# A change to a kernel

A Trainium2 kernel in Tile. Each change is traced through the code before it is run; then its result is given, and at the end why.

## The inputs

From the reference program:

~~~python
D_MODEL = 1024
BATCH = 1
SEQ = 512
DEPTH = 1
EPS = 1e-6
POOL_WINDOWS = (2, 4, 8, 16)
POOL_GROUPS = 4
POOL_WIDTH = D_MODEL // 2
POOL_GROUP_DIM = POOL_WIDTH // POOL_GROUPS
DN_HEADS = 8
DN_HEAD_DIM = 128
DN_WIDTH = DN_HEADS * DN_HEAD_DIM
CONV_WIDTH = 4
CHUNK = 64
PEER_HEADS = 8
N_KEYS = 128
N_EXPERTS = N_KEYS * N_KEYS
PEER_TOPK = 16
PEER_HALF = 128
PEER_QUERY_DIM = 2 * PEER_HALF
PEER_BLOCK = 64
SPLIT_POINTS = (
    POOL_WIDTH,
    POOL_WIDTH + 3 * DN_WIDTH,
    POOL_WIDTH + 4 * DN_WIDTH,
    POOL_WIDTH + 4 * DN_WIDTH + DN_HEADS,
    POOL_WIDTH + 4 * DN_WIDTH + 2 * DN_HEADS,
    POOL_WIDTH + 4 * DN_WIDTH + 2 * DN_HEADS + D_MODEL,
)
IN_COLS = POOL_WIDTH + 4 * DN_WIDTH + 2 * DN_HEADS + 2 * D_MODEL
SSD_HEADS = 16
SSD_HEAD_DIM = 64
SSD_INNER = SSD_HEADS * SSD_HEAD_DIM
SSD_GROUPS = 2
SSD_STATE = 128
SSD_CONV = 4
SSD_SCAN_CHUNK = CHUNK
CONV_DIM = SSD_INNER + 2 * SSD_GROUPS * SSD_STATE
SB_HEADS = 16
SB_HEAD_DIM = 64
SB_BLOCK = 128
def setup_inputs(seed=0):
    out = dict(first_inputs(seed))
    for name, value in second_inputs(seed + 1).items():
        if name != "x":
            out[name + "_2"] = value
    return out
def setup_inputs(seed=0):
    import zlib
    import numpy as np
    out = dict(_drawn_inputs(seed))
    spreads = {}
    factors = {'b_gate_2': 8.0, 'conv_b_2': 3.309}
    for name, (base, spread) in spreads.items():
        noise = np.random.default_rng([zlib.crc32(name.encode()), seed]).standard_normal(out[name].shape)
        drawn = base * np.exp(spread * noise) if base else spread * noise
        out[name] = __import__('jax').numpy.asarray(drawn.astype(out[name].dtype))
    for name, factor in factors.items():
        out[name] = (out[name] * factor).astype(out[name].dtype)
    return out
~~~

## The kernel

This version passes the check below. Parts that the changes do not touch are left out, as marked.

~~~python
from collections import deque
from contextlib import ExitStack
from itertools import zip_longest
import numpy as np
import concourse.bass as bass
import concourse.tile as tile
from concourse import mybir
F32 = mybir.dt.float32
F32R = mybir.dt.float32r
F16 = mybir.dt.float16
BF = mybir.dt.bfloat16
I32 = mybir.dt.int32
U32 = mybir.dt.uint32
AF = mybir.ActivationFunctionType
OP = mybir.AluOpType
AX = mybir.AxisListType
PSUM = bass.MemoryType.PSUM
# ... lines 18 to 20 left out
S, D = 512, 1024
NT = 4
# ... lines 23 to 32 left out
class Engine:
    def __init__(self, k, i, eng, per_elem):
        self.k, self.i, self.eng, self.per_elem, self.last = k, i, eng, per_elem, []
    def __getattr__(self, name):
        f = getattr(self.eng, name)
        if name == "dma_start" or not callable(f):
            return f
        def call(*args, **kw):
# ... lines 41 to 43 left out
            named = [(i == 0 and "out" not in kw, v) for i, v in enumerate(args)]
            named += [(key in ("out", "accum_out"), v) for key, v in kw.items()]
            for out, ap in named:
# ... lines 47 to 49 left out
                if ap.name in self.last and not out:
                    chained = 0.125
                by, end = k.ready.get(ap.name, (None, 0.0))
                if by != self.i:
                    start = max(start, end)
                if out:
                    outs.append(ap.name)
            cost = 0.07 + 0.065 * ("accum_out" in kw) + chained + n * self.per_elem
            self.last = outs
            k.done[self.i] = end = max(k.done[self.i], k.t, start) + cost
            for name in outs:
                k.ready[name] = self.i, end + 0.1
            return f(*args, **kw)
        return call
class Core:
    def __init__(self, k, nc):
        self.nc = nc
        self.vector, self.scalar = Engine(k, 0, nc.vector, 0.00106), Engine(k, 1, nc.scalar, 0.0009)
    def __getattr__(self, name):
        return getattr(self.nc, name)
class K:
    def __init__(self, tc, ctx, a, plan=None):
        self.tc, self.ctx, self.a = tc, ctx, a
        self.done, self.ready, self.counting, self.forced = [0.0, 0.0], {}, True, False
        self.nc = Core(self, tc.nc)
        self.n = 0
        self.plan, self.rec, self.late_low = plan, [], None
# ... lines 77 to 85 stand in the diff
    def dump(self, name, ap):
        if name in self.a:
            self.nc.sync.dma_start(out=self.a[name], in_=ap)
    def spawn(self, gen, delay=0.0, slack=1.5):
        task = [gen, self.t + delay, slack]
        self.bg.append(task)
        return task
    def when(self, t):
        while self.t < t and not self.forced:
            yield t - self.t
    def dve(self, lat=0.2):
        return self.when(self.done[0] + lat)
    def act(self, lat=0.2):
        return self.when(self.done[1] + lat)
    def step(self, task):
        try:
            d = next(task[0])
        except StopIteration:
            self.bg.remove(task)
            return False
        task[1] = max(task[1], self.t - task[2]) + d
        return True
    def pump(self):
        if self.nest:
            return
        self.nest = True
        for task in list(self.bg):
# ... lines 113 to 115 left out
    def drain(self, task):
        nested, self.nest = self.nest, True
        forced, self.forced = self.forced, self.forced or nested
        while task in self.bg:
            if task[1] > self.t and not nested:
                self.t = task[1]
                for o in list(self.bg):
                    if o is not task:
# ... lines 124 to 139 left out
    def tr(self, ps, src, ident):
        self.nc.tensor.transpose(ps, src, ident)
        self.t += 0.11
        self.ready[ps.name] = None, self.t + 0.2
    @staticmethod
    def all(steps):
        for _ in steps:
            pass
    def rsqrt(self, pool, out, v, tag):
        self.all(self.rsqrt_steps(pool, out, v, tag))
# ... lines 150 to 160 left out
    def normed(self, v, pairs, two):
# ... lines 162 to 166 left out
        for k, (dst, src) in enumerate(pairs):
            if two and k % 2:
                self.nc.scalar.activation(dst, src, AF.Copy, scale=rs[:, k:k + 1])
            else:
                self.nc.vector.tensor_scalar(dst, src, rs[:, k:k + 1], None, op0=OP.mult)
# ... lines 172 to 177 left out
    def split(self, src, hi, lo, scale=None):
        nc = self.nc
        if scale is None:
            nc.scalar.copy(hi, src)
            nc.vector.tensor_tensor(lo, src, hi.bitcast(F32), OP.subtract)
        else:
            nc.scalar.activation(hi, src, AF.Copy if isinstance(scale, float) else AF.Identity, scale=scale)
            nc.vector.scalar_tensor_tensor(out=lo, in0=src, scalar=scale, in1=hi.bitcast(F32),
                                           op0=OP.mult, op1=OP.subtract)
    def fetch(self, i):
        if self.plan is None or i in self.fetched or i >= len(self.plan) or not self.raws:
            return
        name, idx = self.plan[i]
        src = self.a[name][idx]
        raw = self.raws.popleft()
        if len(src.shape) == 3:
            src = src.rearrange("p c w -> p (c w)")
        self.nc.sync.dma_start(out=raw, in_=src)
        self.fetched[i] = raw
    def part(self, i):
        if i in self.parted:
            return
        self.parted.add(i)
        if self.plan is not None:
            if i < len(self.plan):
                self.emit_part(i)
            return
        self.done[1] = max(self.done[1], self.t) + 0.07 + 1024 * self.nc.scalar.per_elem
        if self.l_dve(i):
            self.done[0] = max(self.done[0], self.t, self.done[1] + 0.1) + 0.07 + 1024 * self.nc.vector.per_elem
# ... lines 208 to 215 stand in the diff
        self.nc.scalar.copy(h, raw)
        eng = self.nc.vector if self.l_dve(i) else self.nc.gpsimd
        low = lambda: eng.tensor_tensor(l, raw, h.bitcast(F32), OP.subtract)
        low() if self.late_low is None else self.late_low.append(low)
        self.parts[i] = (h, l)
        self.fetched[i] = None
        if self.more or any(raw is r for r in self.raw2):
            self.raws.append(raw)
    def ahead(self, part=True):
        if part:
            self.part(self.cur + 1)
        if self.plan is not None:
            for k in range(self.cur + 2, self.cur + 8):
                self.fetch(k)
    def slab(self, name, *idx):
        i = self.cur
        self.cur += 1
        self.rec.append((name, idx))
        assert self.plan is None or self.plan[i] == (name, idx)
        self.part(i)
        if self.plan is None:
            self.plan, self.counting = self.rec, False
            self.emit_part(i)
            self.plan, self.counting = None, True
        h, l = self.parts.pop(i)
        src = self.a[name][idx]
        if len(src.shape) == 3:
            c = src.shape[1]
            return h.rearrange("p (c w) -> p c w", c=c), l.rearrange("p (c w) -> p c w", c=c)
        return h, l
    def mm3(self, ps, terms, mid=None):
# ... lines 247 to 256 left out
    def proj_feat(self, name, idxs, act, consume, bufs=2, mid=None):
# ... lines 258 to 261 left out
        if self.pending:
# ... lines 263 to 265 left out
            pss = [self.pmm.tile([128, 512], F32, name=self.nm("pf"), tag=tag[0], bufs=tag[1]) for _ in first]
            lag = (2, lag)
            tok = lambda x, half: x.rearrange("p (n t) -> p n t", n=NT)[:, half[0]:half[1] + 1:half[1] - half[0], :]
            for s in range(16 + lag[1]):
                if s == max(lag[1] - 4, 1):
                    hl.append(self.slab(name, first[1]))
                    self.cur -= 1
                if s == 10 and self.spare:
                    self.part(self.cur + 1)
                if s == 8:
                    self.all(self.prep.pop(0))
                if s < 16:
                    feat(s % 8, halves[s // 8])
                for jj in range(2):
                    k = s - lag[jj]
                    if 0 <= k < 16:
                        h, l = hl[jj]
                        c, half = k % 8, halves[k // 8]
                        for n, (x, y) in enumerate(((l, ah), (h, al), (h, ah))):
                            self.mm(tok(pss[jj], half), x[:, c, :], tok(y[:, c, :], half), start=(k == 0 and n == 0),
                                    stop=(k == 15 and n == 2), skip_group_check=True)
                    if k == 15:
                        self.ahead()
                        self.cur += 1 - jj
                        consume(jj, pss[jj])
                if s and self.prep and next(self.prep[0], self) is self:
                    self.prep.pop(0) if s > 8 else None
            while self.prep:
                self.all(self.prep.pop(0))
        for i in idxs:
            h, l = self.slab(name, i)
            kc, w = h.shape[1], h.shape[2]
            for jj in range(w // 128):
                ps = self.pmm.tile([128, 512], F32, name=self.nm("pf"), tag="mm", bufs=bufs)
# ... lines 300 to 305 left out
    def proj_tok(self, name, i, act, consume, tag=("mm", 2), last=False):
        ah, al = act
        per = 1 if last else 2
        pst = [self.pmm.tile([128, per, 256], F32, name=self.nm("pt"), tag=tag[0], bufs=tag[1])
               for _ in range(NT // per)]
        hl = {}
        order = [(hf, t) for hf in range(2) for t in range(NT)]
        if last:
            order.insert(6, order.pop(3))
        for hf, t in order:
            if hf not in hl:
                hl[hf] = self.slab(name, i, hf)
                if last and hf:
                    self.cur -= 1
            h, l = hl[hf]
            sl = slice(t * 128, t * 128 + 128)
            for c in range(4):
                lh, ll = ah[:, 4 * hf + c, sl], al[:, 4 * hf + c, sl]
                for n, (x, y) in enumerate(((ll, h), (lh, l), (lh, h))):
                    self.mm(pst[t // per][:, t % per, :], x, y[:, c, :],
                            start=(hf == 0 and c == 0 and n == 0 and t % per == 0),
                            stop=(hf == 1 and c == 3 and n == 2 and t % per == per - 1),
                            skip_group_check=True)
            self.pump()
            if t == NT - 1:
                self.ahead(not last or hf == 0)
                if last and hf == 0:
                    self.cur += 1
            if hf == 1 and t % per == per - 1:
# ... lines 335 to 346 stand in the diff
        self.nc.vector.scalar_tensor_tensor(out=dst, in0=dst, scalar=1.0, in1=ps, op0=OP.add, op1=OP.mult)
    def softplus(self, pool, out, x, tag):
        nc = self.nc
        shp = list(x.shape)
        def T():
            return pool.tile(shp, F32, name=self.nm("sp"), tag=tag + str(T.k), bufs=1)
        T.k = 0
        ab = T(); T.k = 1
        e = T(); T.k = 2
        s = T(); T.k = 3
        s2 = T(); T.k = 4
        q = T()
        nc.scalar.activation(ab, x, AF.Abs)
        nc.scalar.activation(e, ab, AF.Exp, scale=-1.0)
        nc.vector.tensor_scalar(s, e, 2.0, None, op0=OP.add)
        nc.vector.reciprocal(s, s)
        nc.vector.tensor_tensor(s, s, e, OP.mult)
        nc.vector.tensor_tensor(s2, s, s, OP.mult)
        nc.vector.tensor_scalar(q, s2, 2.0 / 15, 2.0 / 13, op0=OP.mult, op1=OP.add)
        for k in (11, 9, 7, 5, 3, 1):
            nc.vector.tensor_tensor(q, q, s2, OP.mult)
            nc.vector.tensor_scalar(q, q, 2.0 / k, None, op0=OP.add)
        nc.vector.tensor_tensor(q, q, s, OP.mult)
        nc.vector.scalar_tensor_tensor(out=out, in0=x, scalar=0.0, in1=q, op0=OP.max, op1=OP.add)
    def consts(self):
        nc, a = self.nc, self.a
        self.ctx.enter_context(self.tc.manual_schedule())
        cp = self.ctx.enter_context(self.tc.tile_pool(name="consts", bufs=1))
        self.cp = cp
        self.ident = cp.tile([128, 128], F32, name="ident")
        self.vec = cp.tile([128, V_N], F32, name="vec")
        self.wp = self.ctx.enter_context(self.tc.tile_pool(name="weights", bufs=1))
# ... lines 379 to 382 left out
        self.big = self.ctx.enter_context(self.tc.tile_pool(name="big", bufs=1))
    def more_consts(self):
# ... lines 385 to 396 left out
        nc.vector.tensor_copy(self.identb, self.ident)
        yield
        self.pick = cp.tile([128, 16], F32R, name="pick")
        nc.vector.tensor_tensor(self.pick, self.ident[:, 0:16], self.ident[:, 32:48], OP.add)
        self.fold = cp.tile([128, 16], F32, name="fold")
        nc.vector.tensor_tensor(self.fold, self.ident[:, 0:16], self.ident[:, 16:32], OP.add)
# ... lines 403 to 409 left out
    def block1(self):
        with self.tc.tile_pool(name="block1sm", bufs=1) as self.sm:
            self.block1_()
    def block1_(self):
        nc, a, tc = self.nc, self.a, self.tc
        vec = self.vec
        with ExitStack() as ctx:
            big = self.big
            self.pmm = ctx.enter_context(tc.tile_pool(name="b1ps", bufs=1, space=PSUM))
# ... lines 419 to 425 left out
            def norm(t0):
                for t in (t0, t0 + 1):
                    nc.sync.dma_start(out=x_t[:, t, :], in_=a["x"][t * 128:(t + 1) * 128, :])
                    if t == 0:
                        nc.sync.dma_start(out=self.ident, in_=a["c_ident"])
# ... lines 431 to 440 left out
            def narrow_cols():
# ... lines 442 to 445 left out
                self.split(ws, whl[:, :, 0:16], whl[:, :, 16:32])
# ... lines 447 to 453 left out
            self.late_low = []
            self.part(0)
            self.prep = [second, self.more_consts(), narrow_cols()]
            self.all(first)
            for low in self.late_low:
                low()
            self.late_low = None
# ... lines 461 to 465 left out
            def ba():
                pba = self.pmm.tile([128, NT, 16], F32, name="pba", tag="sc", bufs=4)
# ... lines 468 to 482 left out
            def gate_b(i):
# ... lines 484 to 489 left out
                def put_g(j, ps):
                    nc.scalar.activation(sg, ps, AF.Tanh, scale=0.5)
# ... lines 492 to 502 left out
            for i in range(8):
                gate_b(i)
                if i % 2:
                    self.split(zs[:, i // 2, :], of0[:, 0, i // 2, :], of0[:, 1, i // 2, :])
            self.drain(bg1)
            of1 = big_tile("of1", F32R, "F").rearrange("p (k h) t -> p k h t", k=2)
            for h in range(4):
                self.split(zs[:, 4 + h, :], of1[:, 0, h, :], of1[:, 1, h, :])
# ... lines 511 to 514 left out
            for i in range(8):
                def put_y(j, ps, i=i):
# ... lines 517 to 519 left out
                    self.split(merged[:, i, :], mh[:, i, :], ml[:, i, :], 0.5)
# ... lines 521 to 526 left out
            def put_h(i):
                def f(t, ps):
# ... lines 529 to 540 left out
                    elif i == 3 and t == 2:
                        self.part(self.cur + 1)
                        self.all(self.prep[0])
                return f
            for i in range(4):
                self.proj_tok("w_mix_t", i, (mh, ml), put_h(i), tag=(("mm", 2), ("sc", 4))[i % 2], last=(i == 3))
            self.dump("d_h", h_out)
            self.h, self.hn = h_out, hn
    def narrow(self, xn, whl, out, bufs):
        xnh, xnl = xn
        ps = self.pmm.tile([128, 512], F32, name=self.nm("pn"), tag="sc", bufs=bufs)
# ... lines 552 to 559 left out
    def decay_rates(self, pba, narrow):
# ... lines 561 to 564 left out
        nc.scalar.activation(beta, pba[:, :, 0:8], AF.Exp, scale=-1.0)
# ... lines 566 to 582 left out
        pg = self.pmm.tile([128, 2, NT * H1], F32, name="pg", tag="sc", bufs=4)
# ... lines 584 to 586 left out
        nc.scalar.activation(ng, pg[:, 0, :], AF.Copy, scale=-1.0)
# ... lines 588 to 599 left out
    def conv(self, f, ps, base, nf, out, bias=None):
        nc, vec = self.nc, self.vec
        self.convs = [task for task in self.convs if task in self.bg]
        while len(self.convs) > (1 if len(out.shape) == 2 else 3):
            self.drain(self.convs.pop(0))
        cw = lambda j: vec[:, base + j * nf + f:base + j * nf + f + 1]
        y = self.wk.tile([128, 512], F32, name=self.nm("cy"), tag="cy", bufs=5)
        nc.scalar.activation(y, ps, AF.Identity, scale=cw(3), **({} if bias is None else dict(bias=bias)))
# ... lines 608 to 613 left out
        def silu():
            yield from self.dve(0.1)
            nc.scalar.activation(out, y, AF.Tanh, scale=0.5)
# ... lines 617 to 620 left out
    def pool_in(self, xn):
# ... lines 622 to 627 left out
        def pool(gi, xa):
# ... lines 629 to 648 left out
            py = self.pmm.tile([128, 512], F32, name=self.nm("py"), tag="tp", bufs=2)
            self.mm(py, pw[:, gi, :], p, start=True, stop=True)
            self.split(py, yh[:, gi, :], yl[:, gi, :], vec[:, V_PS + gi:V_PS + gi + 1])
# ... lines 652 to 657 left out
    def pool_up(self, xn, merged, blocks):
        nc, wk = self.nc, self.wk
        yh, yl = self.yhl
        for i in blocks:
            sg = wk.tile([128, 528], F32, name=self.nm("sga"), tag="sg", bufs=4)[:, :512]
            def put_g(j, ps, sg=sg):
                nc.scalar.activation(sg, ps, AF.Tanh, scale=0.5)
# ... lines 665 to 671 left out
            for k, sgk in ((i - 1, sg0), (i, sg)):
                ps = self.pmm.tile([128, 512], F32, name=self.nm("pf"), tag="mm", bufs=2)
# ... lines 674 to 689 left out
    def delta_qk(self, gi, g, xn, first, bg):
# ... lines 691 to 695 left out
        def late(hh, j, silu):
            yield from silu
            pk = self.pmm.tile([128, NT, 128], F32, name=self.nm("pk"), tag="tp", bufs=2)
            for n in range(NT):
                self.tr(pk[:, n, :], qk[:, hh, n, j, :], self.ident)
# ... lines 701 to 736 left out
    def delta_v(self, gi, g, xn):
# ... lines 738 to 740 left out
        def late(hh, vt, silu):
# ... lines 742 to 744 left out
            pv = self.pmm.tile([128, NT, 128], F32, name=self.nm("pv"), tag="tp", bufs=2)
            for n in range(NT):
                self.tr(pv[:, n, :], vt[:, n * 128:(n + 1) * 128], self.ident)
# ... lines 748 to 754 left out
    def delta_bg(self, gi, g, zs):
# ... lines 756 to 764 left out
        for hh in range(HG):
            h = h0 + hh
            pd = self.pmm.tile([128, NT, 128], F32, name=self.nm("pd"), tag="sc", bufs=4)
# ... lines 768 to 774 left out
        for hh in range(HG):
            DT = DTs[hh]
            for n2 in range(2):
                pp = self.pmm.tile([128, 2, 2, 128], F32, name=self.nm("pp"), tag="sc", bufs=4)
# ... lines 779 to 830 left out
        pz = self.pmm.tile([128, NU, 32], F32, name=self.nm("pz"), tag="sc", bufs=4)
        pz2 = self.pmm.tile([128, NU, 32], F32, name=self.nm("pz"), tag="sc", bufs=4)
# ... lines 833 to 840 left out
        pz = self.pmm.tile([128, NU, 32], F32, name=self.nm("pz"), tag="sc", bufs=4)
        pz2 = self.pmm.tile([128, NU, 32], F32, name=self.nm("pz"), tag="sc", bufs=4)
# ... lines 843 to 847 left out
        nc.scalar.activation(Uu[0:32, :, 32:64], pz[0:32], AF.Copy, scale=-1.0)
        nc.scalar.activation(Uu[64:96, :, 96:128], pz2[64:96], AF.Copy, scale=-1.0)
# ... lines 850 to 852 left out
        for u8 in range(2):
            us = slice(8 * u8, 8 * u8 + 8)
            pt = self.pmm.tile([64, 8, 64], F32, name=self.nm("pt64"), tag="sc", bufs=4)
            for u in range(8):
                self.tr(pt[:, u, :], Uu[0:64, 8 * u8 + u, 0:64], self.ident[0:64, 0:64])
# ... lines 858 to 860 left out
        for u8 in range(2):
            us = slice(8 * u8, 8 * u8 + 8)
            pz = self.pmm.tile([128, 8, 64], F32, name=self.nm("pz64"), tag="sc", bufs=4)
# ... lines 864 to 870 left out
        for u8 in range(2):
            us = slice(8 * u8, 8 * u8 + 8)
            pz = self.pmm.tile([64, 8, 64], F32, name=self.nm("pw64"), tag="sc", bufs=4)
# ... lines 874 to 878 left out
            nc.scalar.activation(Uu[0:64, us, 64:128], pz, AF.Copy, scale=-1.0)
# ... lines 880 to 885 left out
        for n in range(NT):
            bank = lambda s, n=n: self.pmm.tile([128, HG, 128], F32, name=self.nm(s), tag="sc", bufs=4)
# ... lines 888 to 953 left out
        for hh in range(HG):
            yield from self.when(made[hh])
            ps = self.pmm.tile([128, 512], F32, name=self.nm("tpo"), tag="sc", bufs=4)
            for t in range(NT):
                self.tr(ps[:, t * 128:(t + 1) * 128], vs[:, t, hh, :], self.ident)
# ... lines 959 to 961 left out
    def peer(self):
        with self.tc.tile_pool(name="peersm", bufs=1) as self.sm:
            self.peer_()
    def peer_(self):
        nc, a, tc, sm, big = self.nc, self.a, self.tc, self.sm, self.big
        h = self.h
        NE = 128
        ND = S - 128
        with ExitStack() as ctx:
# ... lines 971 to 973 left out
            Ad = dr.tile([NE // 4, 128, 4, ND], F32, name="Ad")
            pmain = ctx.enter_context(tc.tile_pool(name="pps", bufs=1, space=PSUM))
            self.pmm = pmain
# ... lines 977 to 979 left out
            wf = big.tile([128, D], F32, name="wf", tag="A")
            nc.sync.dma_start(out=wf, in_=a["brow"][:, B_FFN:B_FFN + D].to_broadcast([128, D]))
# ... lines 982 to 989 left out
            hnh = big.tile([128, 8, 512], F32R, name="hnh", tag="F")
            hnl = big.tile([128, 8, 512], F32R, name="hnl", tag="G")
            self.pending = self.feat(hn, hnh, hnl, lambda c: self.vec[:, V_FFN + c:V_FFN + c + 1],
# ... lines 993 to 1031 left out
            def put_q(j, ps):
                if j == 0:
                    nc.vector.tensor_tensor(hn[:, 0, :], hn[:, 0, :], wf, OP.mult)
# ... lines 1035 to 1038 left out
                if j % 2 == 0:
                    k = (j // 2) % 6
                    pair = qh[:, k] if k < 4 else wk.tile([128, 2, 512], F32, name=self.nm("q"), tag="o12", bufs=2)
                    qs.extend((pair[:, 0], pair[:, 1]))
                nc.scalar.copy(qs[j], ps)
                made.append(self.done[1] + 0.2)
            self.l_dve = lambda i: False
            sel = self.spawn(selects())
            self.proj_feat("w_q_t", range(16), (hnh, hnl), put_q)
            def chain():
                while sel in self.bg:
                    yield 1.0
                self.l_dve = lambda i: True
# ... lines 1052 to 1055 left out
            def down(i):
                wh, wl = self.slab("down_t", i)
                ps = pmain.tile([128, 512], F32, name=self.nm("pa"), tag="mm", bufs=2)
                self.mm3(ps[:, :ND], [(wh[:, c, :], wl[:, c, :], hnh[:, c, 128:], hnl[:, c, 128:])
# ... lines 1060 to 1072 left out
            while routing in self.bg and n0 <= NE - 4:
# ... lines 1074 to 1077 left out
            ar = big.tile([128, 2, 4, ND], F32, name="ar", tag="D")
            gr = big.tile([128, 2, ND // 32, 4, 32], F32, name="gr", tag="H")
            def load_g(dst, ib):
                nc.sync.dma_start(out=dst, in_=Gd[:, :, 4 * ib:4 * ib + 4, :].rearrange("b j i t -> j b i t"))
            def load_s(ib):
                if 4 * ib < n0:
                    nc.sync.dma_start(out=ar[:, ib % 2], in_=Ad[ib])
                    load_g(gr[:, ib % 2], ib)
            def weigh(act, g):
                b4 = lambda t_: t_.rearrange("p n (b t) -> p b n t", t=32)
                w = wk.tile([128, 2, ND], F32, name=self.nm("wr"), tag="pr", bufs=1)
                whl = wk.tile([128, 2, 2, ND], F32R, name=self.nm("whl"), tag="st", bufs=2)
                nc.vector.tensor_tensor(b4(w), b4(act), g, OP.mult)
                nc.scalar.copy(whl[:, 0], w)
                nc.vector.tensor_tensor(whl[:, 1], w, whl[:, 0].bitcast(F32), OP.subtract)
                return [(whl[:, 0, k], whl[:, 1, k]) for k in range(2)]
            self.nup = 0
            def up(*items, then=None):
                hl = [self.slab("up_t", i) for i, _ in items]
                n = len(items)
                for t in range(3):
                    sl = slice(t * 128, t * 128 + 128)
                    for j, (_, (wh, wl)) in enumerate(items):
                        uh, ul = hl[j]
                        for k, (l, r) in enumerate(((wh, uh), (wh, ul), (wl, uh))):
                            for f in range(2):
                                self.mm(ys[t][:, f, :], l[:, sl], r[:, f * 512:(f + 1) * 512],
# ... lines 1105 to 1111 stand in the diff
                if self.nup == NE - 11:
# ... lines 1113 to 1123 stand in the diff
                if n0 < NE:
                    stage(load)
                else:
                    load()
                ib += 1
            ctx2.close()
            py = ctx.enter_context(tc.tile_pool(name="pps2", bufs=1, space=PSUM))
            ys = [py.tile([128, 2, 512], F32, name=f"y{t}") for t in range(1, NT)]
            self.pace = (NE * 18 * 512 / 2400 - self.pace2) / (256 - self.ngather)
            def pair(i):
                r = weigh(ar[:, (i // 4) % 2, i % 4:i % 4 + 2, :], gr[:, (i // 4) % 2, :, i % 4:i % 4 + 2, :])
                if i % 4 == 2:
# ... lines 1136 to 1166 stand in the diff
        for src, tmp, vo, io in rows:
            nc.vector.max(out=vo[:, 0:8], in_=src)
        for src, tmp, vo, io in rows:
            nc.vector.max_index(out=io[:, 0:8], in_max=vo[:, 0:8], in_values=src)
        for src, tmp, vo, io in rows:
            nc.vector.match_replace(out=tmp, in_to_replace=vo[:, 0:8], in_values=src, imm_value=-3e38)
        for src, tmp, vo, io in rows:
            nc.vector.max(out=vo[:, 8:16], in_=tmp)
        for src, tmp, vo, io in rows:
            nc.vector.max_index(out=io[:, 8:16], in_max=vo[:, 8:16], in_values=tmp)
    def route(self, t, hs=slice(0, H1)):
        nc, wk = self.nc, self.wk
        W = lambda n, shp, dt=F32, b=1: wk.tile(shp, dt, name=self.nm(n), tag=n, bufs=b)
        nh = hs.stop - hs.start
        v, ix = self.rv[:, t, :, hs], self.rix[:, t, :, hs]
        cand = W("cand", [128, H1, NCAND])[:, hs]
        x, y = v[:, 0], v[:, 1]
        for a0, n, nb in ((0, 1, 16), (1, 2, 8), (3, 2, 4), (5, 3, 2), (8, 8, 1)):
            sh4 = [128, nh, n, nb]
            o = STARTS[a0]
            nc.vector.tensor_tensor(cand[:, :, o:o + n * nb].rearrange("p h (a b) -> p h a b", b=nb),
                                    x[:, :, a0:a0 + n, None].to_broadcast(sh4), y[:, :, None, 0:nb].to_broadcast(sh4), OP.add)
        z = self.ixz[:, hs]
        for f in range(2):
            nc.vector.tensor_copy(z[:, :, f, 1:], ix[:, f, :, :, None].to_broadcast([128, nh, 16, 2]))
        dz = W("dz", [128, H1, 2, 16, 2], F16)[:, hs]
        flat = lambda t_: t_.rearrange("p h f k j -> p (h f) (k j)")
# ... lines 1194 to 1216 left out
        for f, src in enumerate((pos, pb)):
            nc.vector.tensor_copy(pf[:, :, f, :], src.rearrange("p h (k j) -> p (h k) j", j=2))
# ... lines 1219 to 1250 left out
    def gates(self, t, Gd):
# ... lines 1252 to 1255 left out
        ps = self.ptp.tile([128, 4, 128], F32, name=self.nm("pt3"), tag="tp", bufs=2)
        self.tr(ps[:, 0, :], i12[:, 0], self.ident)
        self.tr(ps[:, 1, :], i12[:, 1], self.ident)
        self.tr(ps[:, 2, :], gate.rearrange("p h k -> p (h k)"), self.ident)
        TI, TG = (W(n, [128, 64, 2, 2], F16) for n in ("TI", "TG"))
        part = lambda t_: t_.rearrange("p k (a b) -> p k a b", b=2)
        nc.scalar.copy(TI.rearrange("p a k b -> p k a b"), part(ps[:, 0:2]))
        hi, lo = TG[:, :, 0], TG[:, :, 1]
        g = ps[:, 2].rearrange("p (a b) -> p a b", b=2)
        nc.scalar.activation(hi, g, AF.Copy, scale=GS)
        yield 2.0
        nc.vector.scalar_tensor_tensor(out=lo, in0=g, scalar=GS, in1=hi, op0=OP.mult, op1=OP.subtract)
        def finish(b, s, stg, oh, o1):
# ... lines 1269 to 1272 left out
            nc.scalar.activation(stg[:, :, 8 * s:8 * s + 8].rearrange("p i t -> p t i"), ps, AF.Copy, scale=1 / GS)
# ... lines 1274 to 1278 left out
        for b in range(4):
            stg = self.big.tile([128, 128, 32], F32, name=self.nm("stg"), tag="DH"[b % 2])
            for s in range(4):
# ... lines 1282 to 1290 left out
                yield from self.when(begin + self.gpace)
    def gather(self, hn):
# ... lines 1293 to 1307 left out
        def fetch():
            nonlocal nf
            while (nf < len(items) and items[nf][1] < done[items[nf][0]] + 4
                   and items[nf][1] < 16 * self.routed):
                kind, s = items[nf]
                nc.gpsimd.indirect_dma_start(
                    out=(ru, rv)[kind][:, s % 4, :], out_offset=None, in_=a[("down", "up")[kind]],
# ... lines 1315 to 1318 left out
        for n, (kind, s) in enumerate(items):
# ... lines 1320 to 1332 left out
            yield self.pace
# ... lines 1334 to 1341 left out
    def decay_rows(self, gr, gw, nh, bufs):
        nc = self.nc
        ps = self.pmm.tile([128, 512], F32, name=self.nm("pgr"), tag="sc", bufs=bufs)
        for n in range(NT):
            self.mm(ps[0:32 + nh, n * 128:n * 128 + 128], gw[:, n, :], self.triu, start=True, stop=True)
        nc.scalar.copy(gr[0:32 + nh], ps[0:32 + nh])
        nc.vector.tensor_tensor(gr[32:32 + nh], ps[32:32 + nh], gr[32:32 + nh].bitcast(F32), OP.subtract)
    def decay(self, pd, gr, nh, col, nb, out):
        nc = self.nc
        self.mm(pd, self.identb, self.mnegb[:, None, :].to_broadcast([128, NT, 128]),
                start=True, stop=False, skip_group_check=True)
        self.mm(pd, self.pick[0:32 + nh, col:col + 1].to_broadcast([32 + nh, 128]),
                gr[0:32 + nh].rearrange("p (n i) -> p n i", n=NT), start=False, stop=True, skip_group_check=True)
        for n in range(NT):
            nc.scalar.activation(out[:, n, :], pd[:, n, :], AF.Exp, bias=nb[:, n, col:col + 1])
    def block2(self):
        with self.tc.tile_pool(name="block2sm", bufs=1) as self.sm:
            self.block2_()
    def block2_(self):
        nc, a, tc, sm, big = self.nc, self.a, self.tc, self.sm, self.big
        vec = self.vec
        B8 = lambda n, tag, dt=F32: big.tile([128, 8, 512], dt, name=n, tag=tag)
        TK = lambda n, tag, dt=F32: big.tile([128, NT, D], dt, name=n, tag=tag)
        with ExitStack() as ctx:
            wk = self.wk = ctx.enter_context(tc.tile_pool(name="swk", bufs=1))
            self.pmm = ctx.enter_context(tc.tile_pool(name="sps", bufs=1, space=PSUM))
            ws = wk.tile([128, 8, 16], F32, name="ws2", tag="ws")
            nc.sync.dma_start(out=ws, in_=a["w_dt2"])
            xn = x2h, x2l = B8("x2h", "F", F32R), B8("x2l", "G", F32R)
            self.pending = self.feat(self.xs, x2h, x2l, lambda c: vec[:, V_NPRE + c:V_NPRE + c + 1]), ((1, 2), (0, 3)), 6, ("sc", 2)
            self.x2 = self.h
            self.spawn(self.block_input())
            self.wdt = wk.tile([128, 8, 32], F32R, name="ws2hl", tag="wshl")
# ... lines 1375 to 1381 stand in the diff
                yield from silu
                pt = self.pmm.tile([128, NT, 128], F32, name=self.nm("ptb"), tag="tp", bufs=2)
                for n in range(NT):
                    self.tr(pt[:, n, :], src[:, n * 128:(n + 1) * 128], self.ident)
                copy(dst, pt)
            def put_bc(j, ps):
                if j == 1:
                    self.split(ws, self.wdt[:, :, 0:16], self.wdt[:, :, 16:32])
                silu = self.conv(8 + j, ps, V_CW2, 12, self.bc[:, j, :], bias=vec[:, V_CB2 + 8 + j:V_CB2 + 9 + j])
                if j < 2:
                    silu = turn(self.bc[:, j, :], self.bt[:, j], nc.scalar.copy, silu)
                self.convs.append(self.spawn(silu))
            self.proj_feat("w_in2_t", range(8, 12), xn, put_bc)
            self.scan_rates(xn)
            xt = TK("xt", "C")
            def put_xs(f, ps):
                nonlocal late
                y = wk.tile([128, 512], F32, name=self.nm("xsf"), tag="cy", bufs=5)
                silu = self.conv(f, ps, V_CW2, 12, y, bias=vec[:, V_CB2 + f:V_CB2 + f + 1])
                late = self.spawn(turn(y, xt[:, :, f * 128:(f + 1) * 128], nc.vector.tensor_copy, silu))
                self.convs.append(late)
            self.proj_feat("w_in2_t", range(0, 8), xn, put_xs)
            scan = self.spawn(self.scan(xt, yt, late))
            for i in range(4):
                self.proj_tok("w_z2_t", i, xn,
                              lambda t, ps, i=i: self.silu2(zt[:, t:t + 2, i * 256:i * 256 + 256], ps),
                              tag=("mm" if i else "sd", 2))
# ... lines 1409 to 1424 left out
        with ExitStack() as ctx:
            wk = self.wk = ctx.enter_context(tc.tile_pool(name="bwk", bufs=1))
            self.pmm = ctx.enter_context(tc.tile_pool(name="bps", bufs=1, space=PSUM))
# ... lines 1428 to 1431 left out
            nc.vector.tensor_tensor(self.trilr, self.trilr.bitcast(F32), self.ident, OP.subtract)
# ... lines 1433 to 1438 left out
            def qk_slab(f, which, mid):
                def put(j, ps):
                    scale = (0.125, 1.0)[which]
# ... lines 1442 to 1444 left out
                    for s_ in range(2):
                        nc.scalar.activation(hl[s_][half[s_]], ps[half[s_]], AF.Copy, scale=scale)
                        if which:
                            nc.scalar.dma_start(out=hl[s_][half[1 - s_]].bitcast(F32), in_=hl[s_][half[s_]].bitcast(F32))
                    def rest():
                        for s_ in range(2):
                            nc.vector.scalar_tensor_tensor(out=lo[half[s_]], in0=ps[half[s_]], scalar=scale,
# ... lines 1452 to 1498 left out
            for i in range(8):
                if i >= NG:
                    sgs.append(self.gate2(xn, 44 + i, 8 + i))
                def put_y(j, ps, i=i):
# ... lines 1503 to 1505 left out
                    self.split(merged[:, i, :], mh[:, i, :], ml[:, i, :], 0.5)
                self.proj_feat("w_sb_t", [i], (oh, ol), put_y)
        with ExitStack() as ctx:
            wk = self.wk = ctx.enter_context(tc.tile_pool(name="cwk", bufs=1))
            self.pmm = ctx.enter_context(tc.tile_pool(name="cps", bufs=1, space=PSUM))
# ... lines 1511 to 1524 left out
            def finish(t, vector):
                if vector:
                    nc.vector.scalar_tensor_tensor(out=out[:, t], in0=out[:, t], scalar=scales[t], in1=x2[:, t],
                                                   op0=OP.mult, op1=OP.add)
                else:
                    nc.scalar.activation(out[:, t], out[:, t], AF.Copy, scale=scales[t])
                    nc.gpsimd.tensor_tensor(out[:, t], out[:, t], x2[:, t], OP.add)
                nc.sync.dma_start(out=a["out"][t * 128:(t + 1) * 128, :], in_=out[:, t, :])
            def finish_after(t):
                if t == 1:
                    self.all(norms(0, 2))
                    for k in range(2):
                        finish(k, True)
                elif t == 2:
                    self.all(norms(2, 1))
                    finish(2, True)
                elif t == 3:
                    self.all(norms(3, 1))
                    finish(3, True)
            def put_o(i):
                def f(t, ps):
                    sl = slice(i * 256, i * 256 + 256)
                    n = 1 if i == 3 else 2
                    for k in range(n):
                        nc.scalar.activation(junk, ps[:, k, :], AF.Square, accum_out=ss[:, t + k, i:i + 1])
                    nc.vector.tensor_tensor(out[:, t:t + n, sl], ps, wpost[:, None, sl].to_broadcast([128, n, 256]),
                                            OP.mult)
                    if i == 3:
                        finish_after(t)
# ... lines 1554 to 1561 stand in the diff
            self.nc.vector.scalar_tensor_tensor(out=self.xs[:, t, :], in0=v, scalar=1.0, in1=v, op0=OP.mult, op1=OP.mult,
                                                accum_out=acc)
        else:
            self.nc.scalar.activation(self.xs[:, t, :], v, AF.Square, accum_out=acc)
    def last_norms(self):
        self.square(1, 3)
        yield
        yield
        yield from self.norm_pair(0, 3)
    def norm_pair(self, t, u):
        nc = self.nc
        ss, v1 = self.ss2[:, :, t:u + 1:u - t], self.v1[:, t:u + 1:u - t]
        v = self.cp.tile([128, 2], F32, name=self.nm("me"), tag="me2", bufs=2)
        nc.vector.tensor_scalar(v1, ss[:, 0], 1.0 / D, EPS, op0=OP.mult, op1=OP.add)
        nc.vector.tensor_scalar(v, ss[:, 1], 1.0 / D, None, op0=OP.mult)
        nc.vector.scalar_tensor_tensor(out=v, in0=v1, scalar=EPS, in1=v, op0=OP.mult, op1=OP.add)
        yield from self.normed(v, [(self.xs[:, k, :], self.hw[:, k, :]) for k in (t, u)], t == 1)
    def block_input(self):
        r1 = self.sm.tile([128, NT], F32, name="r1")
        yield 14.0
        self.rsqrt(self.sm, r1, self.v1, "rt4")
        for t in range(NT):
            self.nc.vector.tensor_scalar(self.h[:, t, :], self.hw[:, t, :], r1[:, t:t + 1], None, op0=OP.mult)
            yield 2.0
    def scan_rates(self, xn):
        nc, a, sm, wk = self.nc, self.a, self.sm, self.wk
        pdt = self.pmm.tile([128, NT, 16], F32, name="pdt", tag="sc", bufs=2)
        narrow = self.narrow(xn, self.wdt, pdt, 2)
# ... lines 1590 to 1592 left out
        def rates():
# ... lines 1594 to 1610 left out
            pg = self.pmm.tile([128, 2, NT * 16], F32, name="pg2", tag="sc", bufs=2)
            self.mm(pg[:, 0, :], self.triu, ad, start=True, stop=True)
            self.mm(pg[:, 1, :], self.ones, ad, start=True, stop=True)
            nc.scalar.activation(r["ncs"], pg[:, 0, :], AF.Copy, scale=-1.0)
# ... lines 1615 to 1621 left out
    def scan(self, xt, yt, late):
# ... lines 1623 to 1627 left out
        for g in range(2):
            pc = self.pmm.tile([128, NT, 128], F32, name=self.nm("pcb"), tag="sc", bufs=2)
# ... lines 1630 to 1635 left out
        def across(n):
            for g in range(2):
# ... lines 1638 to 1646 left out
                if n:
                    py = self.pmm.tile([128, 8, 64], F32, name=self.nm("pyo"), tag="sc", bufs=2)
# ... lines 1649 to 1652 left out
        def update(n):
            for g in range(2):
                b8 = lambda t_: t_[:, n, 8 * g:8 * g + 8, None].to_broadcast([128, 8, 64])
                pS = self.pmm.tile([128, 8, 64], F32, name=self.nm("pS2"), tag="sc", bufs=2)
# ... lines 1657 to 1663 left out
        def weights(h):
            pd = self.pmm.tile([128, NT, 128], F32, name=self.nm("pd2"), tag="tp", bufs=2)
            DT = DTs[h] = wk.tile([128, NT, 128], F32, name=self.nm("DT2"), tag="DT", bufs=3)
            self.decay(pd, r["gr"], 16, h, r["ncs"], DT)
        def within(h):
            DT = DTs.pop(h)
# ... lines 1670 to 1673 left out
        def apply(h, DT):
            py = self.pmm.tile([128, NT, 64], F32, name=self.nm("pyd"), tag="sd", bufs=2)
# ... lines 1676 to 1721 left out
    def gate2(self, xn, slab, col, mid=None, fn=AF.Tanh):
        sg = self.wk.tile([128, 512], F32, name=self.nm("sg2"), tag="sg", bufs=4)
        self.proj_feat("w_in2_t", [slab], xn, lambda j, ps: self.nc.scalar.activation(
            sg, ps, fn, scale=0.5, bias=self.hbg[:, col:col + 1]), mid=mid)
        return sg
    def stick(self, s_, vt, og, oh, ol):
# ... lines 1728 to 1732 left out
        for f in range(8):
            q, (k, kl) = self.qk[f, 0][0][s_], self.qk[f, 1]
            k = k[s_]
            ps = self.pmm.tile([128, 3, 512], F32, name=self.nm("psb"), tag=f"sb{s_}", bufs=1)
# ... lines 1737 to 1752 left out
            for p in parts:
# ... lines 1754 to 1756 left out
                if p is parts[0]:
                    yield
            yield
            for t_ in (hi, lo):
                for kb in range(NT):
                    c, n = seg[kb]
                    for kk in range(kb, NT):
                        cc, nn = seg[kk]
                        self.mm(ps[:, c + n - nn:c + n], self.trilr if kk == kb else self.nonesr, t_[:, cc:cc + nn],
                                start=False, stop=(kk == NT - 1 and t_ is lo), skip_group_check=True)
# ... lines 1767 to 1776 left out
            if s_:
                nc.scalar.activation(oh[:, f, :], og[:, f, :], AF.Copy, scale=0.5)
# ... lines 1779 to 1792 left out
def layout(inp):
# ... lines 1794 to 1813 left out
    o["up"] = g["peer_up"][0]
    o["down_t"] = np.ascontiguousarray(o["down"].reshape(128, 128, 8, 128).transpose(0, 3, 2, 1))
    o["up_t"] = o["up"].reshape(128, 128, 1024)
# ... lines 1817 to 1876 left out
~~~

## The check

Each version is built for the chip and then run in the instruction-level simulator with its race detector on. The run must end, and the outputs must be finite and agree with the reference within bounds. A version can fail by a data race, a semaphore race, a deadlock, NaN or inf, wrong values, a read of memory that it has not written, or a refusal by the build. The simulator fills memory that was never written with NaN and refuses most reads of bytes that still belong to an earlier tile. Tile gives a tile its slot at its first write; tiles of one tag take their slots in the order in which the code first writes them, while other ready work may be reordered; a deadlock over slots is found when the kernel is built.

## Change 1, to the kernel above

~~~diff
--- before.py
+++ after.py
@@ -77,9 +77,9 @@
         self.fetched, self.parts, self.parted, self.cur = {}, {}, set(), 0
         self.t, self.bg, self.nest = 0.0, [], False
         self.pending, self.prep, self.convs = None, [], []
-        self.pace, self.pace2, self.gpace = 4.2, 1.0, 4.0
+        self.pace, self.pace2, self.gpace = 4.2, 17.0, 4.0
         self.rpace, self.space, self.routed = 3.4, 2.2, 0
-        self.l_dve, self.spare = (lambda i: True), None
+        self.l_dve, self.spare = (lambda i: True), {}
     def nm(self, s):
         self.n += 1
         return f"{s}_{self.n}"
@@ -208,8 +208,8 @@
     def emit_part(self, i):
         self.fetch(i)
         raw = self.fetched[i]
-        if self.spare:
-            (h, l), self.spare = self.spare, None
+        if i in self.spare:
+            h, l = self.spare.pop(i)
         else:
             h = self.wp.tile([128, 1024], F32R, name=self.nm("wh"), tag="wh", bufs=2)
             l = self.wp.tile([128, 1024], F32R, name=self.nm("wl"), tag="wl", bufs=2)
@@ -335,12 +335,16 @@
                 consume(t + 1 - per, pst[t // per])
     def feat(self, src, dh, dl, scale, pool=None):
         def chunk(c, tiles=range(NT)):
-            ps = (pool or self.pmm).tile([128, 512], F32, name=self.nm("tp"), tag="tp", bufs=2)
-            for t in tiles:
-                self.tr(ps[:, t * 128:(t + 1) * 128], src[:, t, c * 128:(c + 1) * 128], self.ident)
+            n = len(tiles)
+            if c * n % NT == 0:
+                self.tps = (pool or self.pmm).tile([128, NT, 128], F32, name=self.nm("tp"), tag="tp", bufs=2)
+            o = c * n % NT
+            ps = self.tps[:, o:o + n]
+            for j, t in enumerate(tiles):
+                self.tr(ps[:, j], src[:, t, c * 128:(c + 1) * 128], self.ident)
             step = tiles[1] - tiles[0]
             ts = lambda x: x.rearrange("p (n t) -> p n t", n=NT)[:, tiles[0]:tiles[-1] + 1:step, :]
-            self.split(ts(ps), ts(dh[:, c, :]), ts(dl[:, c, :]), scale(c))
+            self.split(ps, ts(dh[:, c, :]), ts(dl[:, c, :]), scale(c))
         return chunk
     def silu2(self, dst, ps):
         self.nc.scalar.activation(dst, ps, AF.Tanh, scale=0.5)
@@ -1105,7 +1109,7 @@
                                         start=(self.nup == 0 and k == 0), stop=(self.nup + j == NE - 1 and k == 2))
                         self.pump()
                         if t == 2 and j < n - 1:
-                            self.part(self.cur + 1)
+                            then(t, j)
                     if then:
                         then(t)
                 self.nup += n
@@ -1113,11 +1117,10 @@
                     self.more = False
                     self.raws = deque(r for r in self.raws if any(r is b for b in self.raw2))
                 self.ahead()
-                if self.nup == NE - 3:
+                if self.nup == NE - 4:
                     assert not any(r is x for r in self.fetched.values() for x in xraw + hraw)
                     self.wf = xraw[0]
                     nc.sync.dma_start(out=self.wf, in_=a["brow"][:, B_FIN:B_FIN + D].to_broadcast([128, D]))
-                    self.l_dve = lambda i: False
             ib = 0
             while n0 < NE or ib < 2:
                 load = (lambda: load_s(ib)) if ib < 2 else None
@@ -1136,31 +1139,44 @@
                     load_s(i // 4 + 2)
                 return [(i + k, r[k]) for k in range(2)]
             pend = pair(0)
-            for i in range(0, NE - 2, 2):
+            for i in range(0, NE - 4, 2):
                 two, pend = pend, pair(i + 2)
                 up(two[0])
-                if i == NE - 4:
-                    self.spare = [hnh[:, 2 * k:2 * k + 2, :].rearrange("p c t -> p (c t)") for k in range(2)]
-                    self.part(self.cur + 2)
+                if i == NE - 6:
+                    for j in range(2):
+                        self.spare[self.cur + 3 + j] = [hnh[:, 4 * j + 2 * k:4 * j + 2 * k + 2, :].rearrange("p c t -> p (c t)")
+                                                        for k in range(2)]
+                    self.part(self.cur + 3)
                 up(two[1])
-            self.part(self.cur + 2)
+            self.part(self.cur + 3)
+            last = pend + pair(NE - 2)
             self.drain(gather[0])
             self.hw = big.tile([128, NT, D], F32, name="hw", tag="D")
             self.xs = big.tile([128, NT, D], F32, name="xs", tag="A")
-            self.weigh_tile(0, nc.gpsimd)
+            self.weigh_tile(0)
             self.square(0, 0)
-            def add(t):
+            def add(t, j=None):
+                if j == 0:
+                    self.late_low = []
+                    self.part(self.cur)
+                    self.all(self.norm_pair(1, 2))
+                    for low in self.late_low:
+                        low()
+                    self.late_low = None
+                elif j == 1:
+                    self.part(self.cur + 1)
+                if j is not None:
+                    return
                 h2 = h[:, t + 1, :].rearrange("p (f d) -> p f d", f=2)
                 nc.vector.tensor_tensor(h2, h2, ys[t], OP.add)
-                self.weigh_tile(t + 1, nc.gpsimd if t == 2 else nc.vector)
+                self.weigh_tile(t + 1)
                 self.square(0, t + 1)
                 if t < 2:
                     self.square(1, t + 1)
                 else:
                     self.square(1, 0)
-                    self.all(self.norm_pair(1, 2))
                     self.prep = [self.last_norms()]
-            up(*pend, then=add)
+            up(*last, then=add)
             self.dump("d_hy", h)
     def top16(self, *rows):
         nc = self.nc
@@ -1375,7 +1391,7 @@
             self.bc = wk.tile([128, 4, 512], F32, name="bc", tag="bc")
             self.bt = wk.tile([128, 2, NT, 128], F32, name="bt", tag="bt")
             third = big.tile([128, 2, 1024], F32R, name="third", tag="C")
-            self.spare = third[:, 0], third[:, 1]
+            self.spare[self.cur + 2] = third[:, 0], third[:, 1]
             zt, yt, vt, og = TK("zt", "A"), TK("yt", "B"), TK("v2t", "H"), B8("og", "D")
             late = None
             def turn(src, dst, copy, silu):
@@ -1554,8 +1570,8 @@
                 return f
             for i in range(4):
                 self.proj_tok("w_out_t", i, (mh, ml), put_o(i), tag=(("mm", 2), ("sc", 4))[i % 2], last=(i == 3))
-    def weigh_tile(self, t, eng=None):
-        (eng or self.nc.vector).tensor_tensor(self.hw[:, t, :], self.h[:, t, :], self.wf, OP.mult)
+    def weigh_tile(self, t):
+        self.nc.vector.tensor_tensor(self.hw[:, t, :], self.h[:, t, :], self.wf, OP.mult)
     def square(self, k, t, vector=False):
         v, acc = (self.h, self.hw)[k][:, t, :], self.ss2[:, k, t:t + 1]
         if vector:
~~~

### Trace

1. Hunks in order.
 a. `pace2` goes 1.0 to 17.0; `spare` becomes a dict.
 b. `emit_part` takes the spare pair only for its own index, otherwise tags "wh"/"wl" (bufs=2).
 c. `feat.chunk` puts the transposes of one or two chunks into a `[128, NT, 128]` PSUM tile of tag "tp", kept in `self.tps`.
 d. `up` calls `then(t, j)` in place of `self.part(self.cur + 1)`.
 e. The `wf` load moves to `nup == NE - 4`; `l_dve = False` is dropped there.
 f. The pair loop ends two items sooner; two spares lie over `hnh[:, 0:8]`; the final `up` has four items; `add` takes `j`.
 g. Block 2 keys its spare `self.cur + 2`.
 h. `weigh_tile` always runs on VectorE.

2. `pace2`. `self.pace = (128*18*512/2400 - 17)/(256 - ngather)` has a numerator of 474.5 instead of 490.5. The gather is stepped slightly faster. It still ends at `self.drain(gather[0])`, and its own `fetch` limits do not use the pace. This alters issue order only.

3. `chunk` with four tiles: n = 4, so `c * 4 % 4 == 0` always. A new tile is made each time, o = 0, and ps is `[128, 4, 128]`, 2048 bytes, one bank. The destination view with step 1 has the same shape.

4. `chunk` with halves ((1,2),(0,3)), n = 2. The driver runs `feat(s % 8, halves[s // 8])`. At s=0, c=0: new tile, o=0. At s=1, c=1: 2 % 4 = 2, no new tile, o=2, columns 2:4. At s=7, c=7: 14 % 4 = 2, written beside c=6. At s=8, c=0 starts a new tile. For tiles (0,3), source tile 3 lands at j=1, and `ts(dh)` slices 0:4:3, giving token tiles 0 and 3 in that order. The values match, and only written columns are read.

5. Could TensorE write columns 2:4 of the bank while ScalarE and VectorE read 0:2? That pairing in one bank × quadrant is what the Trainium skill's PSUM page calls a collision. Both halves belong to one tile, and Tile orders same-bank accesses of two engines within a tensor. It costs time, not correctness. The transposes accumulate nothing, so cleared or set bits of the other half do not matter.

6. Could an open half-used tile deadlock tag "tp"? That needs two other "tp" tiles first written between an even chunk and its odd partner. The printed pending loop has no `pump()` between s=0 and s=1; `self.all(self.prep.pop(0))` at s=8 precedes a fresh tile. `last_norms` uses no PSUM in its printed lines. What the block 1 prep generators do is partly left out.

7. Slab numbers near the end of peer; let B+n be the slab of `up` item n. The loop's last i is 122, with `two` = items 122, 123 and `pend` = 124, 125. `up(two[0])` leaves cur = B+123, nup = 123, and its `ahead` has parted B+124. Then `spare[self.cur + 3 + j]` names B+126 and B+127, and `part(self.cur + 3)` emits B+126 into `hnh[:, 0:2]` and `hnh[:, 2:4]`, each 1024 elements. `up(two[1])` leaves cur = B+124, and `ahead` emits B+125 into the "wh" slot of B+123, whose matmuls are already issued. The next `part(self.cur + 3)` emits B+127 into `hnh[:, 4:8]`.

8. Has `fetched[B+126]` an entry when it is emitted out of order? Fetches ascend; with B+124 consumed, B+125 takes the first free raw buffer and B+126 the second. This needs at least two buffers in `raw2`, whose definition is left out. The restriction to `raw2` comes at nup = 117, with fetches then reaching at most B+116+7 = B+123. B+123 is parted in the `ahead` after item 121. So the assert at nup = 124 finds no `xraw` or `hraw`, and `hraw` is drained before the `hnh` write at nup = 123 even if it shares that memory.

9. Is `hnh` still needed? `down` reads it for `n0` below NE, and the loop `while n0 < NE` finishes before the pair loop. Tile orders the new writes after those reads. Block 2's `x2h` of tag "F" is first written after the last `up` matmuls have been issued, so its slot wait can be met.

10. `last = pend + pair(NE - 2)`. Pair 126 makes a third `whl` in tag "st", bufs=2: it takes pair 122's slot, last read by items 122 and 123, both issued. Pairs 124 and 126 stay live together, exactly two slots. `load_s(33)` tests 132 < n0, with n0 bounded by NE = 128, so nothing is loaded. `ar` (tag "D") is read before `hw` takes D. Pair 126 reads rows `126 % 4 = 2` to 3, in range.

11. Final `up`: slabs B+124 to B+127, cur = B+128, nup = 124 during the matmuls. Stop needs `124 + j == 127`, so j=3, k=2. Start was given at nup = 0. At nup = 128 neither trigger matches, while 117 and 124 were both hit by single-item calls.

12. `then(t, j)` with `then=None`? It needs n > 1; both loop calls pass one item, and `ys` does not exist before `py`. Closed by `j < n - 1`.

13. t=2, j=0: `part(self.cur)` emits B+128 into the slot of B+124, whose last matmul (t=2, j=0) is already issued. j=1 emits B+129 into the slot of B+125, likewise finished. j=2 returns at `if j is not None`.

14. The deferred low for B+128: `emit_part` returns its raw buffer to `raws` before the low subtract reads it. Could a fetch refill it first, giving wrong weights? Between them stands only `self.all(self.norm_pair(1, 2))`, which calls neither `fetch` nor `pump` in the printed lines; the lows then run before j=1's `part`. The lambda's `l`, `raw`, `h` are that call's locals. "wl" is first written there in the right order.

15. `norm_pair(1, 2)` now precedes `add(2)`. It reads `ss2` and `hw` of tiles 1 and 2. `add(0)` and `add(1)` have weighed and squared them (t < 2 also does `square(1, t + 1)`). The later squares write only `xs[:, 3]` and `xs[:, 0]`, not the normalized tiles 1 and 2. Tiles 0 and 3 are finished by `last_norms` before the second half of `feat`.

16. Block 2: cur = B+128 when the spare is keyed, so the key is B+130. B+128 and B+129 are already emitted. After the second `slab` and `self.cur -= 1`, cur = B+129, and at s == 10 `part(self.cur + 1)` is B+130. It belongs to range(8, 12), so `third` is read before `xt` takes tag "C". In the counting run `slab` emits index B+130 itself and pops the same key.

17. `wf` is loaded at nup = 124, before `weigh_tile(0)`. VectorE reads and writes SBUF fp32 there, which is legal. Keeping `l_dve` moves the subtract from GpSimd to VectorE with the same operands.

18. No fault follows from the printed lines. The riskiest new access is the early write over all of `hnh`, closed by `while n0 < NE` ending before the pair loop and by the B+123 bound on old raw buffers. Next is the deferred low, closed by its run before any new fetch. Residual doubt is the left-out size of `raw2` and the other `feat` callers. The forecast is a pass.

Verdict before the run: it passes the check (chance of passing: 83 in 100).

### Result

The version passed the check. It also gave the right result on a Trainium2 chip.

## Why change 1 passed

A near version deadlocked:

~~~text
DeadlockException: Deadlock detected!
Tile wh_1692_15390 (needed by I-15392, InstTensorCopy from kernel.py::43) is waiting for a slot of tag 'wh' of pool 'weights' (bufs=2); all of that tag's slots are held by wh_1688_15380, wh_1690_15385.
If the tiles on a line above must be live at the same time, raise bufs= for their tag or give some of them another tag.
  line 1889, in kernel: nc = program(arrays, {"out": (S, D)}, K.main)
  line 1882, in program: plan = emit(nc, tensors(nc, arrays, outs), run)
  line 1863, in emit: with tile.TileContext(nc) as tc:
~~~

From that version to this one:

~~~diff
--- before.py
+++ after.py
@@ -80,5 +80,5 @@
         self.pace, self.pace2, self.gpace = 4.2, 17.0, 4.0
         self.rpace, self.space, self.routed = 3.4, 2.2, 0
-        self.l_dve, self.spare = (lambda i: True), []
+        self.l_dve, self.spare = (lambda i: True), {}
     def nm(self, s):
         self.n += 1
@@ -209,6 +209,6 @@
         self.fetch(i)
         raw = self.fetched[i]
-        if self.spare:
-            h, l = self.spare.pop(0)
+        if i in self.spare:
+            h, l = self.spare.pop(i)
         else:
             h = self.wp.tile([128, 1024], F32R, name=self.nm("wh"), tag="wh", bufs=2)
@@ -1144,6 +1144,7 @@
                 up(two[0])
                 if i == NE - 6:
-                    self.spare = [[hnh[:, 4 * j + 2 * k:4 * j + 2 * k + 2, :].rearrange("p c t -> p (c t)")
-                                   for k in range(2)] for j in range(2)]
+                    for j in range(2):
+                        self.spare[self.cur + 3 + j] = [hnh[:, 4 * j + 2 * k:4 * j + 2 * k + 2, :].rearrange("p c t -> p (c t)")
+                                                        for k in range(2)]
                     self.part(self.cur + 3)
                 up(two[1])
@@ -1391,5 +1392,5 @@
             self.bt = wk.tile([128, 2, NT, 128], F32, name="bt", tag="bt")
             third = big.tile([128, 2, 1024], F32R, name="third", tag="C")
-            self.spare = [(third[:, 0], third[:, 1])]
+            self.spare[self.cur + 2] = third[:, 0], third[:, 1]
             zt, yt, vt, og = TK("zt", "A"), TK("yt", "B"), TK("v2t", "H"), B8("og", "D")
             late = None
~~~

The tightest place is the four-item `up(*last, then=add)`. Its first line takes every slab before any matmul of the call, so four `h` tiles are live together while tag `wh` has two slots. In the counting pass `part` emits nothing and `slab` calls `emit_part(i)` itself, so the four emissions stand in a row. The spare keys are set at `self.cur` = B+123, giving B+126 and B+127. B+124 and B+125 therefore take the two `wh` slots, and `if i in self.spare` sends the other two to `hnh`.

The near version popped whichever spare came first. In the counting pass B+123, the slab of `up(two[1])`, took one and B+124 the other, leaving B+125, B+126 and B+127 for `wh`. The message fits: it arises in `plan = emit(...)`, and the names wh_1688, wh_1690, wh_1692 are consecutive emissions, likely those three slabs. The third copy waits for slots whose last readers, the t=2 matmuls, stand on TensorE in the written order that `manual_schedule` keeps, behind t=0 matmuls that read the tile this copy has to fill. The rule, from the message, is that tiles live together must not exceed the tag's bufs. The planned pass of the near version was not run.

The trace in hindsight. The forecast was right. Steps 7 and 13 carried it: B+126 and B+127 go to `hnh`, and B+128 and B+129 reuse the slots of B+124 and B+125. That holds for the planned pass. The counting pass, where `slab` emits all four in a row and the near version failed, was never counted for this call; step 16 touched that pass only for B+130. Step 8 rested on the unprinted `raw2`, and step 6 partly on unprinted prep generators; the pass settles both doubts for this build. The chip run with the right result stands beside it.

To carry over. When a call takes several slabs at once and some get spare buffers, count the slots of the tag in both the counting pass and the planned pass, and check that each spare goes to the slab index meant for it whatever the order of emission.
